# A change to a kernel

A Trainium2 kernel in Tile. Each change is traced through the code before it is run; then its result is given, and at the end why.

## The inputs

From the reference program:

~~~python
D_MODEL = 2048
BATCH = 1
SEQ = 1024
DEPTH = 1
DEC_BATCH = 1
DEC_SEQ = 512
PAST_LEN = 128
MIX_WIDTH = D_MODEL
HEAD_DIM = 128
ATTN_WIDTH = MIX_WIDTH // 2
N_HEADS = ATTN_WIDTH // HEAD_DIM
N_KV = 2
GROUP = N_HEADS // N_KV
KV_WIDTH = N_KV * HEAD_DIM
WINDOW = 128
BLOCK = 128
ROPE_THETA = 10000.0
GMLP_WIDTH = MIX_WIDTH - ATTN_WIDTH
GMLP_HEAD_DIM = 128
N_GMLP_HEADS = GMLP_WIDTH // GMLP_HEAD_DIM
CHUNK = 128
PLE_DIM = 256
EPS = 1e-6
IN_SPLITS = (
    ATTN_WIDTH,
    ATTN_WIDTH + KV_WIDTH,
    ATTN_WIDTH + 2 * KV_WIDTH,
    2 * ATTN_WIDTH + 2 * KV_WIDTH,
    2 * ATTN_WIDTH + 2 * KV_WIDTH + GMLP_WIDTH,
    2 * ATTN_WIDTH + 2 * KV_WIDTH + 2 * GMLP_WIDTH,
)
IN_WIDTH = 2 * ATTN_WIDTH + 2 * KV_WIDTH + 3 * GMLP_WIDTH
kernel_name = "hymba_window_gqa_gmlp_sandwich_ple_encoder"
_drawn_inputs = setup_inputs
def setup_inputs(seed: int = 0) -> dict:
    key = jax.random.key(seed)
    ks = jax.random.split(key, 16)
    f = jnp.float32
    nrm = jax.random.normal
    return {
        "x_prompt": nrm(ks[0], (BATCH, SEQ, D_MODEL), f),
        "x_sample": nrm(ks[1], (DEC_BATCH, DEC_SEQ, D_MODEL), f),
        "p_prompt": nrm(ks[2], (DEPTH, BATCH, SEQ, PLE_DIM), f),
        "p_sample": nrm(ks[3], (DEPTH, DEC_BATCH, DEC_SEQ, PLE_DIM), f),
        "pre_norm_g": 1.0 + 0.05 * nrm(ks[4], (DEPTH, D_MODEL), f),
        "w_in": nrm(ks[5], (DEPTH, D_MODEL, IN_WIDTH), f) * D_MODEL ** -0.5,
        "attn_sink": 0.5 * nrm(ks[6], (DEPTH, N_HEADS), f),
        "gmlp_ln_g": 1.0 + 0.05 * nrm(ks[7], (DEPTH, GMLP_WIDTH), f),
        "gmlp_ln_b": 0.02 * nrm(ks[8], (DEPTH, GMLP_WIDTH), f),
        "gmlp_ws": nrm(ks[9], (DEPTH, N_GMLP_HEADS, CHUNK, CHUNK), f) * CHUNK ** -0.5,
        "gmlp_bs": 1.0 + 0.05 * nrm(ks[10], (DEPTH, N_GMLP_HEADS, CHUNK), f),
        "w_out": nrm(ks[11], (DEPTH, MIX_WIDTH, D_MODEL), f) * MIX_WIDTH ** -0.5,
        "post_norm_g": 1.0 + 0.05 * nrm(ks[12], (DEPTH, D_MODEL), f),
        "w_pe": nrm(ks[13], (DEPTH, PLE_DIM, D_MODEL), f) * PLE_DIM ** -0.5,
        "w_pg": nrm(ks[14], (DEPTH, D_MODEL, D_MODEL), f) * D_MODEL ** -0.5,
    }
def setup_inputs(seed=0):
    import zlib
    import numpy as np
    out = dict(_drawn_inputs(seed))
    spreads = {}
    factors = {'attn_sink': 8.0, 'gmlp_ln_b': 6.411}
    for name, (base, spread) in spreads.items():
        noise = np.random.default_rng([zlib.crc32(name.encode()), seed]).standard_normal(out[name].shape)
        drawn = base * np.exp(spread * noise) if base else spread * noise
        out[name] = __import__('jax').numpy.asarray(drawn.astype(out[name].dtype))
    for name, factor in factors.items():
        out[name] = (out[name] * factor).astype(out[name].dtype)
    return out
~~~

## The kernel

This version passes the check below.

~~~python
import heapq
from contextlib import ExitStack
import concourse.bass as bass
import concourse.tile as tile
from concourse import mybir
from concourse.masks import make_identity
from concourse._compat import with_exitstack
F32 = mybir.dt.float32
F32R = mybir.dt.float32r
AF = mybir.ActivationFunctionType
ALU = mybir.AluOpType
P = 128
D = 2048
KT = D // P
T = 512
NH = 8
EPS = 1e-6
SCALE = float(P) ** -0.5
TOK = 1536
HT = TOK // 2
CH = HT // 2
NB = TOK // P
HB = HT // P
ORDER = (3, 5, 7, 1, 4, 2, 6)
A_OF = {1: (1, (0, 0), (1, 1)), 2: (1, (1, 0), (1, 1)), 3: (0, (0, 0)), 4: (0, (1, 1)),
        5: (1, (0, 0), (0, 1)), 6: (-1, (1, 0), (0, 0)), 7: (-1, (0, 1), (1, 1))}
B_OF = {1: (1, (0, 0), (1, 1)), 2: (0, (0, 0)), 3: (-1, (0, 1), (1, 1)), 4: (-1, (1, 0), (0, 0)),
        5: (0, (1, 1)), 6: (1, (0, 0), (0, 1)), 7: (1, (1, 0), (1, 1))}
class Line:
    def __init__(self):
        self.now = 0.0
        self.jobs = []
        self.count = 0
    def spawn(self, gen, after=0.0):
        self.count += 1
        heapq.heappush(self.jobs, (self.now + after, self.count, gen))
    def _step(self):
        due, c, gen = heapq.heappop(self.jobs)
        self.now = max(self.now, due)
        try:
            wait = next(gen)
            heapq.heappush(self.jobs, (max(self.now - 1.5, due) + wait, c, gen))
        except StopIteration:
            pass
    def spend(self, us):
        self.now += us
    def run_due(self):
        while self.jobs and self.jobs[0][0] <= self.now:
            self._step()
    def until(self, done):
        while not done():
            self._step()
def lazy(make):
    yield from make()
def when(done):
    while not done():
        yield 0.5
@with_exitstack
def tile_encoder_layer(ctx: ExitStack, tc: tile.TileContext, xT, pT, wall, pre_g, post_g, sink,
                       ln_g, ln_b, wsT, bs, cos, sin, mask, out):
    nc = tc.nc
    const = ctx.enter_context(tc.tile_pool(name="const", bufs=1))
    ap_ = ctx.enter_context(tc.tile_pool(name="ap", bufs=8))
    arp = ctx.enter_context(tc.tile_pool(name="arp", bufs=8))
    wtp = ctx.enter_context(tc.tile_pool(name="wtp", bufs=3))
    wrp = ctx.enter_context(tc.tile_pool(name="wrp", bufs=4))
    cp = ctx.enter_context(tc.tile_pool(name="cp", bufs=16))
    wk = ctx.enter_context(tc.tile_pool(name="wk", bufs=6))
    s4p = ctx.enter_context(tc.tile_pool(name="s4p", bufs=5))
    pp = ctx.enter_context(tc.tile_pool(name="pp", bufs=4))
    small = ctx.enter_context(tc.tile_pool(name="small", bufs=2))
    psm = ctx.enter_context(tc.tile_pool(name="psm", bufs=2, space=bass.MemoryType.PSUM))
    pss = ctx.enter_context(tc.tile_pool(name="pss", bufs=4, space=bass.MemoryType.PSUM))
    dram = ctx.enter_context(tc.tile_pool(name="dram", bufs=1, space=bass.MemoryType.DRAM))
    E = mybir.EngineType
    ctx.enter_context(tc.manual_schedule(engines={E.PE, E.DVE, E.Activation, E.Pool, E.SP}))
    line = Line()
    def work(name):
        return wk.tile([P, HT], F32, tag="wk", name=name)
    def four(name, shape=None, dt=F32):
        return s4p.tile(shape or [P, 1024], dt, tag="s4", name=name)
    def spare(name, yes):
        return arp.tile([P, HT], F32, tag="ar", name=name) if yes else work(name)
    def banks(name):
        return psm.tile([P, 2, T], F32, tag="ps", name=name)
    def side(name):
        return pss.tile([P, T], F32, tag="sd", name=name)
    def scratch(name, shape):
        return dram.tile(shape, F32, tag=name, name=name)
    def load(dst, src):
        nc.sync.dma_start(out=dst, in_=src)
    store = load
    ident = const.tile([P, P], F32, tag="ident", name="ident")
    make_identity(nc, ident)
    ones = const.tile([P, P], F32, tag="ones", name="ones")
    nc.vector.memset(ones, 1.0)
    nhalf = const.tile([P, HB], F32, tag="nhalf", name="nhalf")
    nc.vector.memset(nhalf, -0.5)
    def add(eng, o, a, b):
        eng.tensor_tensor(out=o, in0=a, in1=b, op=ALU.add)
    def sub(eng, o, a, b):
        eng.tensor_tensor(out=o, in0=a, in1=b, op=ALU.subtract)
    def mul(eng, o, a, b):
        eng.tensor_tensor(out=o, in0=a, in1=b, op=ALU.mult)
    V, G = nc.vector, nc.gpsimd
    def split_to(src, hi, lo, us=1.2):
        nc.scalar.activation(hi, src, AF.Copy)
        yield us
        sub(V, lo, src, hi.bitcast(F32))
    def halves(t):
        return t.rearrange("p (c x) -> p c x", c=2)
    def mm3(ps, l, r, start, stop, us):
        nc.tensor.matmul(ps, lhsT=l[0], rhs=r[0], start=start, stop=False)
        nc.tensor.matmul(ps, lhsT=l[0], rhs=r[1], start=False, stop=False)
        nc.tensor.matmul(ps, lhsT=l[1], rhs=r[0], start=False, stop=stop)
        line.spend(3 * us)
    def cols(c, n):
        return [("c", c + i) for i in range(n)]
    def grps(c, n, off=0):
        return [("g", c, off + i * P) for i in range(n)]
    w_k, w_v = grps(0, 2), grps(0, 2, 256)
    w_ga = cols(4, 4) + cols(12, 4)
    w_q = cols(8, 4) + cols(16, 4)
    w_u = cols(20, 4) + cols(36, 4)
    w_vg = grps(24, 4) + grps(28, 4)
    w_gg = cols(32, 4) + cols(40, 4)
    w_y = grps(44, 4) + cols(48, 12)
    w_pg = grps(62, 4) + cols(66, 12)
    C_PE = 60
    def load_w(dst, f, h):
        if f[0] == "c":
            load(dst, wall[f[1], :, h * 1024:(h + 1) * 1024])
            return
        for i in range(2):
            src = wall[f[1] + 2 * h + i].rearrange("p (k n) -> p k n", k=4)
            load(dst[:, i * 512:(i + 1) * 512].rearrange("p (k n) -> p k n", k=4),
                 src[:, :, f[2]:f[2] + P])
    class Sweep:
        def __init__(self, name, a, pairs, leave):
            self.name, self.a, self.pairs, self.leave = name, a, pairs, leave
            n = len(pairs)
            self.u, self.v = [None] * n, [None] * n
    weights, raw, operands, passes = {}, {}, {}, [0]
    def make_weights(j, sw, pr, i):
        nm = f"{sw.name}{pr}_{i}"
        sign, *quarters = B_OF[pr]
        rs = []
        for kh, n in quarters:
            r = wrp.tile([P, 1024], F32, tag="wr", name=f"wr{nm}_{n}{kh}")
            load_w(r, sw.pairs[i][n][0], kh)
            rs.append(r)
        yield 9.0
        if sign:
            (add if sign > 0 else sub)(G, rs[0], rs[0], rs[1])
            yield 3.5
        yield from when(lambda: passes[0] >= j - 2)
        w = wtp.tile([P, 2, 1024], F32R, tag="wt", name=f"wt{nm}")
        yield from split_to(rs[0], w[:, 0, :], w[:, 1, :])
        weights[j] = w
    def fetch_operand(s, sw, pr, k):
        nm = f"{sw.name}{pr}_{k}"
        sign, *quarters = A_OF[pr]
        rs = []
        for pool, tag, (th, kh) in zip((arp, wk), ("ar", "wk"), quarters):
            r = pool.tile([P, HT], F32, tag=tag, name=f"ar{nm}_{th}{kh}")
            load(r, sw.a[th][kh][k])
            rs.append(r)
        if sign:
            yield 9.0
            (add if sign > 0 else sub)(V, rs[0], rs[0], rs[1])
        raw[s, k] = rs[0]
    def split_operand(s, sw, pr, k):
        yield from when(lambda: (s, k) in raw)
        a = ap_.tile([P, 2, HT], F32R, tag="a", name=f"a{sw.name}{pr}_{k}")
        yield from split_to(raw.pop((s, k)), a[:, 0, :], a[:, 1, :], 1.0)
        operands[s, k] = a
    def leave_product(sw, pr, i, ps):
        nm = f"{sw.name}_{i}"
        p = ps[:, :, 0:CH]
        if pr == 3:
            sw.u[i] = cp.tile([P, HT], F32, tag="c", name=f"u{nm}")
            nc.scalar.activation(halves(sw.u[i]), p, AF.Copy)
            return
        if pr == 5:
            sw.v[i] = cp.tile([P, HT], F32, tag="c", name=f"v{nm}")
        u, v = halves(sw.u[i]), halves(sw.v[i])
        if pr == 7:
            sub(V, v, p, v)
            return
        if pr == 1:
            add(V, v, v, p)
            add(V, u, u, p)
            return
        n, h = {5: (1, 0), 4: (0, 0), 2: (0, 1), 6: (1, 1)}[pr]
        if pr == 5:
            nc.scalar.activation(v, p, AF.Copy)
            o = spare(f"o{nm}_{pr}", sw.name != "a" and i < 5)
            add(V, halves(o), u, p)
        elif pr == 4:
            o = spare(f"o{nm}_{pr}", i < 5)
            add(V, halves(o), v, p)
            nc.scalar.activation(v, p, AF.Copy)
        elif pr == 2:
            o = sw.v[i]
            add(V, v, v, p)
            sub(V, u, u, p)
        else:
            o = sw.u[i]
            add(V, u, u, p)
        yield 1.3
        yield from sw.leave(sw.pairs[i][n], h, o)
    def norm_job(acc, name, into):
        ps = side(f"ss_{name}")
        for t in range(HB):
            nc.tensor.matmul(ps[:, t:t + 1], lhsT=acc[:, t * P:(t + 1) * P], rhs=ones[:, 0:1],
                             start=True, stop=True)
        line.spend(0.5)
        yield 0.8
        col = small.tile([P, HB], F32, tag="rstd", name=f"rstd_{name}")
        V.tensor_scalar(out=col, in0=ps[:, 0:HB], scalar1=1.0 / D, scalar2=EPS,
                        op0=ALU.mult, op1=ALU.add)
        yield 0.4
        G.tensor_tensor(out=col, in0=col, in1=nhalf, op=ALU.pow)
        yield 2.0
        dg = work(f"dg_{name}")
        V.tensor_tensor(out=dg.rearrange("p (t q) -> p t q", t=HB),
                        in0=ident.unsqueeze(1).broadcast_to([P, HB, P]),
                        in1=col.unsqueeze(2).broadcast_to([P, HB, P]), op=ALU.mult)
        yield 2.0
        rb = four(f"rb_{name}")
        for c in range(2):
            ps = side(f"rb_{name}{c}")
            nc.tensor.matmul(ps[:, 0:CH], lhsT=ones, rhs=dg[:, c * CH:(c + 1) * CH], start=True, stop=True)
            line.spend(0.65)
            nc.scalar.activation(rb[:, c * CH:(c + 1) * CH], ps[:, 0:CH], AF.Copy)
        yield 0.8
        into.append(rb)
    def accumulate(acc, first, x, sq, eng):
        if first:
            nc.scalar.activation(acc[:, 0:HT], x, AF.Square)
            return
        nc.scalar.activation(sq, x, AF.Square)
        yield 1.2
        add(eng, acc[:, 0:HT], acc[:, 0:HT], sq)
    pre_sb = const.tile([P, KT], F32, tag="pre", name="pre_sb")
    pq, wpe, x0, x_acc, x_rb, x_sum = {}, {}, {}, [], [], [0, 0]
    def pe_operand(k, h):
        r = arp.tile([P, HT], F32, tag="ar", name=f"pr{k}_{h}")
        load(r, pT[k * P:(k + 1) * P, h * HT:(h + 1) * HT])
        yield 5.0
        a = ap_.tile([P, 2, HT], F32R, tag="a", name=f"pa{k}_{h}")
        yield from split_to(r, a[:, 0, :], a[:, 1, :], 1.0)
        pq[k, h] = a
    def pe_weights(i):
        r = wrp.tile([P, 1024], F32, tag="wr", name=f"wrpe{i}")
        load(r, wall[C_PE + i // 2, :, (i % 2) * 1024:(i % 2 + 1) * 1024])
        yield 4.5
        w = wtp.tile([P, 2, 1024], F32R, tag="wt", name=f"wtpe{i}")
        yield from split_to(r, w[:, 0, :], w[:, 1, :])
        wpe[i] = w
    def x0_tile(k):
        t = cp.tile([P, HT], F32, tag="c", name=f"x0_{k}")
        load(t, xT[k * P:(k + 1) * P, 0:HT])
        x0[k] = t
        yield 7.0 + 0.6 * k
        if k == 0:
            x_acc.append(four("accx0"))
        yield from accumulate(x_acc[0], k == 0, t, None if k == 0 else work(f"sq{k}"), G)
        x_sum[0] += 1
    def after(done, *gens):
        yield from when(done)
        for g in gens:
            line.spawn(g)
    post_sb = const.tile([P, KT], F32, tag="post", name="post_sb")
    sink_sb = const.tile([P, NH], F32, tag="sink", name="sink_sb")
    nsink = const.tile([P, NH], F32, tag="nsink", name="nsink")
    mask_sb = const.tile([P, 3 * P], F32, tag="mask", name="mask_sb")
    lng = const.tile([P, NH], F32, tag="lng", name="lng")
    lnb = const.tile([P, NH], F32, tag="lnb", name="lnb")
    tab = {}
    def load_late():
        load(post_sb, post_g)
        load(sink_sb, sink.partition_broadcast(P))
        load(mask_sb, mask)
        for t, src in ((lng, ln_g), (lnb, ln_b)):
            load(t, src.rearrange("o (h p) -> p (o h)", p=P))
        for nm, src in (("cos", cos), ("sin", sin)):
            tab[nm] = four(nm)
            load(tab[nm], src)
        yield 9.0
        V.tensor_scalar(out=nsink, in0=sink_sb, scalar1=-1.0, scalar2=None, op0=ALU.mult)
    pe_d = [[scratch(f"pe{j}_{h}", [P, HT]) for h in range(2)] for j in range(KT)]
    def leave_pe(j, h, ps):
        o = arp.tile([P, HT], F32, tag="ar", name=f"pe{j}_{h}")
        V.tensor_copy(out=halves(o), in_=ps[:, :, 0:CH])
        yield 1.6
        store(pe_d[j][h], o)
    line.spawn(pe_weights(0))
    for k in range(2):
        line.spawn(pe_operand(k, 0))
    for k in range(2):
        line.spawn(pe_operand(k, 1), 0.1)
    line.spawn(pe_weights(1), 0.2)
    line.run_due()
    line.spend(0.3)
    line.run_due()
    load(pre_sb, pre_g)
    for k in range(KT):
        line.spawn(x0_tile(k), 0.1)
    line.spawn(after(lambda: x_sum[0] == KT, lazy(lambda: norm_job(x_acc[0], "x0", x_rb))), 20.0)
    def embed():
        for j in range(16):
            line.until(lambda: j // 4 in wpe)
            if j in (1, 6):
                line.spawn(pe_weights(2 + j // 4))
            if j == 8:
                line.spawn(load_late())
            if j == 12:
                line.spawn(make_weights(1, *items[1]))
            w = wpe[j // 4]
            for h in range(2):
                line.until(lambda: (0, h) in pq and (1, h) in pq)
                ps = banks(f"pspe{j}_{h}")
                for k in range(2):
                    a = (j % 4) * 256 + k * P
                    for c in range(2):
                        mm3(ps[:, c, 0:CH], [w[:, s, a:a + P] for s in range(2)],
                            [pq[k, h][:, s, c * CH:(c + 1) * CH] for s in range(2)], k == 0, k == 1, 0.1733)
                    line.run_due()
                line.spawn(leave_pe(j, h, ps), 0.1)
    hn = [[[scratch(f"h{t}{q}_{k}", [P, HT]) for k in range(8)] for q in range(2)] for t in range(2)]
    def normed(t, k, rb):
        V.scalar_tensor_tensor(out=t, in0=t, scalar=pre_sb[:, k:k + 1], in1=rb[:, 0:HT],
                               op0=ALU.mult, op1=ALU.mult)
    def quarters(tile_of):
        return [[[tile_of(8 * q + k, t) for k in range(8)] for q in range(2)] for t in range(2)]
    a_x = quarters(lambda k, t: hn[t][k // 8][k % 8])
    embedded = []
    def first_operand(k):
        if k >= 4:
            yield from when(lambda: embedded)
        raw[0, k] = x0[k]
        yield from split_operand(0, sweeps[0], 3, k)
    def x0_normed():
        yield from when(lambda: x_rb)
        for k in range(KT):
            normed(x0[k], k, x_rb[0])
            if k < 8:
                line.spawn(first_operand(k), 1.3)
            yield 2.2
            store(hn[0][k // 8][k % 8], x0[k])
    q_d = [[scratch(f"q{g}_{h}", [4, P, HT]) for h in range(2)] for g in range(2)]
    k_d = [scratch(f"k{g}", [P, TOK]) for g in range(2)]
    v_d = [scratch(f"v{g}", [NB, P, P]) for g in range(2)]
    vg_d = [scratch(f"vg{h}", [HB, P, 1024]) for h in range(2)]
    gu_d = [[scratch(f"gu{i}_{h}", [P, HT]) for h in range(2)] for i in range(8)]
    gum_d = [[scratch(f"gum{i}_{h}", [P, HT]) for h in range(2)] for i in range(8)]
    at_d = [[scratch(f"at{g}_{h}", [4, P, HT]) for h in range(2)] for g in range(2)]
    m1 = [[scratch(f"ma{i}_{h}", [P, HT]) for h in range(2)] for i in range(8)]
    m2 = [[scratch(f"mm{i}_{h}", [P, HT]) for h in range(2)] for i in range(8)]
    y_d = [[scratch(f"y{k}_{h}", [P, HT]) for h in range(2)] for k in range(KT)]
    x2_d = [[scratch(f"x2{k}_{h}", [P, HT]) for h in range(2)] for k in range(KT)]
    y_acc, y_rb, y_sum = [None, None], [[], []], [0, 0]
    attended, mixed = set(), set()
    vg_left, qkv_left = [0, 0], [0]
    def rope(o, h, dst, name):
        b = work(f"rb{name}")
        segs = ((0, HT, 0),) if h == 0 else ((0, 256, HT), (256, HT, 0))
        for s, e, p in segs:
            c, sn = tab["cos"][:, p:p + e - s], tab["sin"][:, p:p + e - s]
            mul(V, b[0:64, s:e], o[64:128, s:e], sn[64:128])
            mul(V, b[64:128, s:e], o[0:64, s:e], sn[0:64])
            mul(G, o[:, s:e], o[:, s:e], c)
        yield 4.5
        add(G, o, o, b)
        yield 3.0
        store(dst, o)
        qkv_left[0] += 1
    def turned(o, name, dst, left, i):
        t = work(f"tn{name}")
        for c in range(2):
            ps = side(f"tn{name}{c}")
            for j in range(3):
                s = c * CH + j * P
                nc.tensor.transpose(ps[:, j * P:(j + 1) * P], o[:, s:s + P], ident)
            line.spend(0.33)
            nc.scalar.activation(t[:, c * CH:(c + 1) * CH], ps[:, 0:CH], AF.Copy)
        yield 2.5
        store(dst, t.rearrange("p (t d) -> p t d", t=HB))
        left[i] += 1
    come = {}
    def prepare(f, h, early):
        kind, i = f[1], f[2]
        nm = f"{kind}{i}_{h}"
        if kind == "ga":
            line.until(lambda: all((i // 4, n) in attended for n in range(h * HB, (h + 1) * HB)))
            t = come[kind, i, h] = spare(f"at{nm}", early)
            load(t, at_d[i // 4][h][i % 4])
        elif kind == "gg":
            line.until(lambda: all((h, c) in mixed for c in range(2)))
            t = come[kind, i, h] = spare(f"gm{nm}", early)
            load(t, gum_d[i][h])
        elif kind == "pg":
            t, x = come[kind, i, h] = spare(f"lp{nm}", early), four(f"lx{nm}")
            load(t, pe_d[i][h])
            load(x[:, 0:HT], x2_d[i][h])
    def leave(f, h, o):
        kind, i = f[1], f[2]
        nm = f"{kind}{i}_{h}"
        if kind == "q":
            yield from rope(o, h, q_d[i // 4][h][i % 4], nm)
        elif kind == "k":
            yield from rope(o, h, k_d[i][:, h * HT:(h + 1) * HT], nm)
        elif kind == "v":
            yield 3.0
            yield from turned(o, nm, v_d[i][h * HB:(h + 1) * HB].rearrange("t p d -> p t d"), qkv_left, 0)
        elif kind == "vg":
            nc.scalar.activation(o, o, AF.Gelu)
            yield 5.0
            yield from turned(o, nm, vg_d[h][:, :, i * P:(i + 1) * P].rearrange("t p d -> p t d"), vg_left, h)
        elif kind == "u":
            nc.scalar.activation(o, o, AF.Gelu)
            yield 1.8
            store(gu_d[i][h], o)
        elif kind in ("ga", "gg"):
            nc.scalar.activation(o, o, AF.Silu)
            yield 1.2
            mul(V, o, o, come.pop((kind, i, h)))
            yield 1.8
            store((m1 if kind == "ga" else m2)[i][h], o)
        elif kind == "y":
            if y_acc[h] is None:
                y_acc[h] = four(f"accy{h}")
                yield from accumulate(y_acc[h], True, o, None, V)
            else:
                yield from accumulate(y_acc[h], False, o, work(f"sqy{nm}"), V)
            y_sum[h] += 1
            store(y_d[i][h], o)
        elif kind == "pg":
            t, x = come.pop((kind, i, h))
            nc.scalar.activation(o, o, AF.Sigmoid)
            yield 1.2
            mul(V, o, o, t)
            yield 1.5
            add(G, o, o, x[:, 0:HT])
            yield 3.0
            store(out[i * P:(i + 1) * P, h * HT:(h + 1) * HT], o)
    def span_of(n):
        lo, hi = (0, 8) if n < 8 else (8, 12)
        return max(lo, n - 1), min(hi, n + 2)
    def attend_qk(g, n, into):
        b0, b1 = span_of(n)
        w = (b1 - b0) * P
        nm = f"{g}_{n}"
        h, off = n // HB, (n % HB) * P
        r = [work(f"aq{nm}"), work(f"ak{nm}")]
        load(r[0][:, 0:512].rearrange("p (i t) -> p i t", i=4),
             q_d[g][h][:, :, off:off + P].rearrange("i p t -> p i t"))
        load(r[1][:, 0:w], k_d[g][:, b0 * P:b1 * P])
        yield 9.0
        q = four(f"qs{nm}", [P, 2, 512], F32R)
        ks = four(f"ks{nm}", [P, 2, 512], F32R)
        nc.scalar.activation(q[:, 0, :], r[0][:, 0:512], AF.Copy)
        nc.scalar.activation(ks[:, 0, 0:w], r[1][:, 0:w], AF.Copy)
        yield 0.8
        sub(V, q[:, 1, :], r[0][:, 0:512], q[:, 0, :].bitcast(F32))
        yield 0.6
        sub(V, ks[:, 1, 0:w], r[1][:, 0:w], ks[:, 0, 0:w].bitcast(F32))
        yield 1.2
        into.append((q, ks))
    def attend_v(g, n, into):
        b0, b1 = span_of(n)
        w = (b1 - b0) * P
        nm = f"{g}_{n}"
        r = work(f"av{nm}")
        load(r[:, 0:w].rearrange("p (b d) -> p b d", b=b1 - b0), v_d[g][b0:b1].rearrange("b p d -> p b d"))
        yield 9.0
        vs = four(f"vs{nm}", [P, 2, 512], F32R)
        yield from split_to(r[:, 0:w], vs[:, 0, 0:w], vs[:, 1, 0:w], 0.8)
        yield 0.8
        into.append(vs)
    def attend(g, n, got):
        b0, b1 = span_of(n)
        m0 = (b0 - n + 1) * P
        nb = b1 - b0
        w = nb * P
        nm = f"{g}_{n}"
        h, off = n // HB, (n % HB) * P
        yield from when(lambda: got)
        q, ks = got.pop()
        mx = small.tile([P, 4], F32, tag="mx", name=f"mx{nm}")
        sm = small.tile([P, 4], F32, tag="sm", name=f"sm{nm}")
        es = small.tile([P, 4], F32, tag="es", name=f"es{nm}")
        gv = []
        line.spawn(attend_v(g, n, gv), 1.0)
        ss, ps_ = [], []
        def reduce(i):
            hd = 4 * g + i
            p = pp.tile([P, 3 * P], F32, tag="p", name=f"p{nm}_{i}")
            V.tensor_tensor_reduce(out=p[:, 0:w], in0=ss[i][:, 0:w], in1=mask_sb[:, m0:m0 + w],
                                   op0=ALU.add, op1=ALU.min, scale=-SCALE,
                                   scalar=nsink[:, hd:hd + 1], accum_out=mx[:, i:i + 1])
            ps_.append(p)
        def expo(i):
            nc.scalar.activation(ps_[i][:, 0:w], ps_[i][:, 0:w], AF.Exp, scale=-1.0, bias=mx[:, i:i + 1],
                                 accum_out=sm[:, i:i + 1])
        for i in range(6):
            if i < 4:
                ss.append(side(f"s{nm}_{i}"))
                mm3(ss[i][:, 0:w], [q[:, x, i * P:(i + 1) * P] for x in range(2)],
                    [ks[:, x, 0:w] for x in range(2)], True, True, w / 2400. + 0.0133)
            if 1 <= i < 5:
                reduce(i - 1)
            if i >= 2:
                expo(i - 2)
            yield 1.0
        add(V, es, mx, sink_sb[:, 4 * g:4 * g + 4])
        yield 0.3
        nc.scalar.activation(es, es, AF.Exp)
        yield 0.6
        add(V, sm, sm, es)
        V.reciprocal(out=sm, in_=sm)
        yield 0.6
        for i in range(4):
            nc.scalar.activation(ps_[i][:, 0:w], ps_[i][:, 0:w], AF.Copy, scale=sm[:, i:i + 1])
        yield 4.0
        pts = {}
        def turn(b):
            tp = side(f"t{nm}_{b}")
            for i in range(4):
                nc.tensor.transpose(tp[:, i * P:(i + 1) * P], ps_[i][:, b * P:(b + 1) * P], ident)
            line.spend(0.43)
            yield 0.4
            pt = pts[b] = four(f"pt{nm}_{b}", [P, 2, 512], F32R)
            yield from split_to(tp, pt[:, 0, :], pt[:, 1, :], 0.9)
        def weigh(b):
            mm3(o, [vs[:, x, b * P:(b + 1) * P] for x in range(2)],
                [pts[b][:, x, :] for x in range(2)], b == 0, b == nb - 1, 0.2266)
        yield from turn(0)
        yield from turn(1)
        yield from when(lambda: gv)
        vs = gv[0]
        yield 2.0
        o = side(f"o{nm}")
        weigh(0)
        if nb > 2:
            yield from turn(2)
            yield 2.0
        for b in range(1, nb):
            weigh(b)
        yield 0.8
        t = work(f"ao{nm}")
        nc.scalar.activation(t[:, 0:512], o, AF.Copy)
        yield 1.5
        store(at_d[g][h][:, :, off:off + P].rearrange("i p t -> p i t"),
              t[:, 0:512].rearrange("p (i t) -> p i t", i=4))
        attended.add((g, n))
    def attention(h):
        jobs = [(g, n) for n in range(h * HB, (h + 1) * HB) for g in range(2)]
        got = [[] for _ in jobs]
        line.spawn(attend_qk(*jobs[0], got[0]))
        yield 12.0
        for i, jb in enumerate(jobs):
            if i + 1 < len(jobs):
                line.spawn(attend_qk(*jobs[i + 1], got[i + 1]), 10.0)
            yield from attend(*jb, got[i])
    def mix_tables():
        tab["ws"], tab["bt"] = four("ws"), four("bt")
        load(tab["ws"], wsT)
        b = four("bs_b")
        load(b, bs.partition_broadcast(P))
        yield 9.0
        for j in range(2):
            ps = side(f"wsum{j}")
            nc.tensor.matmul(ps, lhsT=ones, rhs=tab["ws"][:, j * 512:(j + 1) * 512], start=True, stop=True)
            line.spend(0.87)
            yield 1.0
            for i in range(4):
                hd = 4 * j + i
                s = slice(hd * P, (hd + 1) * P)
                V.scalar_tensor_tensor(out=tab["bt"][:, s], in0=ps[:, i * P:(i + 1) * P],
                                       scalar=lnb[:, hd:hd + 1], in1=b[:, s], op0=ALU.mult, op1=ALU.add)
    def mixing(h, c):
        vn = []
        for t in range(3):
            z = four(f"vn{h}{c}{t}")
            load(z, vg_d[h][3 * c + t])
            vn.append(z)
        yield 7.0
        nm = f"{h}{c}"
        mv = small.tile([P, 3, 2], F32, tag="mv", name=f"mv{nm}")
        rv = small.tile([P, 3], F32, tag="rv", name=f"rv{nm}")
        for t, z in enumerate(vn):
            sb = small.tile([P, 2, 6], F32, tag="st", name=f"st{nm}{t}")
            for hf in range(2):
                V.bn_stats(out=sb[:, hf, :], in_=z[:, hf * 512:(hf + 1) * 512])
            V.bn_aggr(out=mv[:, t, :], in_=sb)
            V.tensor_scalar(out=rv[:, t:t + 1], in0=mv[:, t, 1:2], scalar1=EPS, scalar2=None, op0=ALU.add)
            yield 1.8
        G.tensor_tensor(out=rv, in0=rv, in1=nhalf[:, 0:3], op=ALU.pow)
        yield 2.0
        for t, z in enumerate(vn):
            V.tensor_scalar(out=z, in0=z, scalar1=mv[:, t, 0:1], scalar2=rv[:, t:t + 1],
                            op0=ALU.subtract, op1=ALU.mult)
            yield 1.2
        for hd in range(8):
            line.spawn(mix_head(h, c, hd, vn))
            yield 5.0
        yield from when(lambda: mix_count.get((h, c)) == 8)
        mixed.add((h, c))
    mix_count = {}
    def mix_head(h, c, hd, vn):
        s = slice(hd * P, (hd + 1) * P)
        g = pp.tile([P, 3 * P], F32, tag="p", name=f"gm{h}{c}{hd}")
        load(g, gu_d[hd][h][:, c * CH:(c + 1) * CH])
        yield 7.0
        ps = side(f"mx{h}{c}{hd}")
        for t in range(3):
            nc.tensor.matmul(ps[:, t * P:(t + 1) * P], lhsT=vn[t][:, s], rhs=tab["ws"][:, s],
                             start=True, stop=True)
        line.spend(0.66)
        yield 0.5
        m = pp.tile([P, 3 * P], F32, tag="p", name=f"mx{h}{c}{hd}")
        V.scalar_tensor_tensor(out=m.rearrange("p (t q) -> p t q", t=3),
                               in0=ps[:, 0:CH].rearrange("p (t q) -> p t q", t=3),
                               scalar=lng[:, hd:hd + 1],
                               in1=tab["bt"][:, s].unsqueeze(1).broadcast_to([P, 3, P]),
                               op0=ALU.mult, op1=ALU.add)
        yield 0.9
        mul(V, m, m, g)
        yield 1.5
        store(gum_d[hd][h][:, c * CH:(c + 1) * CH], m)
        mix_count[h, c] = mix_count.get((h, c), 0) + 1
    def small_jobs():
        yield from when(lambda: qkv_left[0] == 24)
        yield from attention(0)
        yield from mix_tables()
        for h in range(2):
            yield from when(lambda: vg_left[h] == 8)
            for c in range(2):
                yield from mixing(h, c)
        yield from attention(1)
    def tagged(ws, kind):
        return [(w, kind, i) for i, w in enumerate(ws)]
    tk, tv, tq = tagged(w_k, "k"), tagged(w_v, "v"), tagged(w_q, "q")
    tvg, tu = tagged(w_vg, "vg"), tagged(w_u, "u")
    tga, tgg = tagged(w_ga, "ga"), tagged(w_gg, "gg")
    ty, tpg = tagged(w_y, "y"), tagged(w_pg, "pg")
    vgu = list(zip(tvg, tu))
    m_ = [m1, m2]
    a_y = quarters(lambda k, t: m_[k // 8][k % 8][t])
    a_p = quarters(lambda k, t: x2_d[k][t])
    sweeps = [
        Sweep("a", a_x, [tuple(tk), tuple(tv)] + [tuple(tq[2 * i:2 * i + 2]) for i in range(4)] + vgu[0:2], leave),
        Sweep("b", a_x, vgu[2:8], leave),
        Sweep("c", a_x, list(zip(tgg, tga)), leave),
        Sweep("y", a_y, [(ty[i], ty[i + 8]) for i in range(8)], leave),
        Sweep("p", a_p, [(tpg[i], tpg[i + 8]) for i in range(8)], leave),
    ]
    todo = {}
    def along(name, pr, i, gen, after=0.0):
        todo.setdefault((name, pr, i), []).append((gen, after))
    def x1_squares(k):
        t = work(f"x1_{k}")
        load(t, xT[k * P:(k + 1) * P, HT:TOK])
        yield 9.0
        if k == 0:
            x_acc.append(four("accx1"))
        yield from accumulate(x_acc[1], k == 0, t, t, G)
        x_sum[1] += 1
        if x_sum[1] == KT:
            line.spawn(norm_job(x_acc[1], "x1", x_rb), 2.5)
    def x1_normed(k):
        t = work(f"xb{k}") if k < 12 else cp.tile([P, HT], F32, tag="c", name=f"xb{k}")
        load(t, xT[k * P:(k + 1) * P, HT:TOK])
        if k >= 8:
            r = arp.tile([P, HT], F32, tag="ar", name=f"ara7_{k - 8}")
            load(r, a_x[0][1][k - 8])
        yield 9.0
        yield from when(lambda: len(x_rb) > 1)
        normed(t, k, x_rb[1])
        yield 1.4
        if k >= 8:
            sub(V, r, r, t)
            raw[2, k - 8] = r
        store(hn[1][k // 8][k % 8], t)
    for k in range(KT):
        along("a", 3, k // 2, x1_squares(k), 4.0 * (k % 2))
    for k in range(8):
        along("a", 5, 2 + (k + 4) % 8 // 2, x1_normed(8 + k), 4.0 * (k % 2))
        along("a", 1, k, x1_normed(k))
    def x2_tile(k, h, direct=None):
        y = four(f"y{k}_{h}")
        x = work(f"x{k}_{h}") if direct is None else arp.tile([P, HT], F32, tag="ar", name=f"x{k}_{h}")
        load(y[:, 0:HT], y_d[k][h])
        load(x, xT[k * P:(k + 1) * P, h * HT:(h + 1) * HT])
        yield 9.0
        yield from when(lambda: y_rb[h])
        V.scalar_tensor_tensor(out=y[:, 0:HT], in0=y[:, 0:HT], scalar=post_sb[:, k:k + 1],
                               in1=y_rb[h][0][:, 0:HT], op0=ALU.mult, op1=ALU.mult)
        yield 2.0
        add(V, x, x, y[:, 0:HT])
        if direct is not None:
            raw[direct, k] = x
        yield 1.8
        store(x2_d[k][h], x)
    S_P = 4 * len(ORDER)
    for h in range(2):
        name = ("y", 2, 0) if h == 0 else ("p", 3, 0)
        along(*name, after(lambda h=h: y_sum[h] == KT, lazy(lambda h=h: norm_job(y_acc[h], f"y{h}", y_rb[h]))), 1.0)
    for k in range(8):
        along("y", 2, 1 + k * 7 // 8, x2_tile(8 + k, 0), 2.0)
        along("y", 6, k, x2_tile(k, 0, S_P))
        along("p", 3, 1 + k * 7 // 8, x2_tile(8 + k, 1), 2.0)
        along("p", 1, k, x2_tile(k, 1))
    segs = [(sw, pr) for sw in sweeps for pr in ORDER]
    items = [(sw, pr, i) for sw, pr in segs for i in range(len(sw.pairs))]
    made_along = {(0, k) for k in range(8)} | {(2, k) for k in range(8)} | {(S_P, k) for k in range(8)}
    line.spawn(make_weights(0, *items[0]), 34.0)
    line.spawn(x0_normed(), 25.0)
    embed()
    pq.clear()
    embedded.append(True)
    line.spawn(make_weights(2, *items[2]))
    j = 0
    for s, (sw, pr) in enumerate(segs):
        n = len(sw.pairs)
        out_of = {5: (1, 0), 4: (0, 0), 2: (0, 1), 6: (1, 1)}.get(pr)
        for i in range(n):
            if j + 3 < len(items):
                line.spawn(make_weights(j + 3, *items[j + 3]), 1.5)
            if out_of:
                prepare(sw.pairs[i][out_of[0]], out_of[1], 0 < i < 3)
            for gen, due in todo.get((sw.name, pr, i), ()):
                line.spawn(gen, due)
            for k in range(8):
                if s + 1 < len(segs) and k * n // 8 == i and (s + 1, k) not in made_along:
                    line.spawn(fetch_operand(s + 1, *segs[s + 1], k), 0.6 + 4.0 * (k * n % 8 >= 4))
            line.run_due()
            line.until(lambda: j in weights)
            w = weights.pop(j)
            ps = banks(f"ps{sw.name}{pr}_{i}")
            for k in range(8):
                line.until(lambda: (s, k) in operands)
                a = operands[s, k]
                for c in range(2):
                    mm3(ps[:, c, 0:CH], [w[:, x, k * P:(k + 1) * P] for x in range(2)],
                        [a[:, x, c * CH:(c + 1) * CH] for x in range(2)], k == 0, k == 7, 0.1733)
                    line.run_due()
                if i == n - 1:
                    del operands[s, k], a
                    if s + 1 < len(segs):
                        line.spawn(split_operand(s + 1, *segs[s + 1], k), 0.2)
                line.run_due()
            line.spawn(leave_product(sw, pr, i, ps), 0.2)
            del w, ps
            j += 1
            passes[0] = j
        if pr == ORDER[-1] and sw.name == "a":
            line.spawn(small_jobs())
    line.until(lambda: not line.jobs)
def _columns(w):
    n = w.shape[1] // P
    return w.reshape(KT, P, n, P).transpose(2, 1, 0, 3).reshape(n, P, KT * P)
def _groups(w):
    n = w.shape[1] // T
    return w.reshape(4, 4, P, n, T).transpose(3, 0, 2, 1, 4).reshape(4 * n, P, 4 * T)
def kernel(**inputs):
    import numpy as np
    import concourse.bacc as _bacc
    from concourse.bass_utils import run_bass_kernel_spmd as _run
    a = {k: np.asarray(v) for k, v in inputs.items()}
    xT = np.ascontiguousarray(np.concatenate([a["x_prompt"][0], a["x_sample"][0]], 0).T)
    pT = np.ascontiguousarray(np.concatenate([a["p_prompt"][0, 0], a["p_sample"][0, 0]], 0).T)
    w_in, w_out, w_pe, w_pg = a["w_in"][0], a["w_out"][0], a["w_pe"][0], a["w_pg"][0]
    q, ga = _columns(w_in[:, 0:1024]), _columns(w_in[:, 1536:2560])
    u, gg = _columns(w_in[:, 2560:3584]), _columns(w_in[:, 4608:5632])
    parts = [_groups(w_in[:, 1024:1536]), ga[0:4], q[0:4], ga[4:8], q[4:8], u[0:4],
             _groups(w_in[:, 3584:4608]), gg[0:4], u[4:8], gg[4:8]]
    parts += [_groups(w_out[:, 0:512]), _columns(w_out[:, 512:])]
    parts.append(w_pe.reshape(2, P, 2, 8, P).transpose(2, 1, 3, 0, 4).reshape(2, P, 2048))
    parts += [_groups(w_pg[:, 0:512]), _columns(w_pg[:, 512:])]
    wall = np.ascontiguousarray(np.concatenate(parts, 0))
    e = np.arange(0, P, 2, dtype=np.float32) / np.float32(P)
    inv = (np.float32(1.0) / (10000.0 ** e.astype(np.float64)).astype(np.float32)).astype(np.float32)
    ang = (np.arange(1024, dtype=np.float32)[None, :] * inv[:, None]).astype(np.float64)
    c, s = np.cos(ang).astype(np.float32), np.sin(ang).astype(np.float32)
    cos = np.ascontiguousarray(np.concatenate([c, c], 0))
    sin = np.ascontiguousarray(np.concatenate([s, -s], 0))
    d = np.arange(P)[:, None] + P - np.arange(3 * P)[None, :]
    mask = np.where(np.abs(d) <= P, 0.0, -1e30).astype(np.float32)
    cn = np.ascontiguousarray
    arrays = {
        "xT": xT, "pT": pT, "wall": wall,
        "pre_g": cn(a["pre_norm_g"][0].reshape(KT, P).T),
        "post_g": cn(a["post_norm_g"][0].reshape(KT, P).T),
        "sink": cn(a["attn_sink"][0].reshape(1, NH)),
        "ln_g": cn(a["gmlp_ln_g"][0].reshape(1, 1024)),
        "ln_b": cn(a["gmlp_ln_b"][0].reshape(1, 1024)),
        "wsT": cn(a["gmlp_ws"][0].transpose(2, 0, 1).reshape(P, NH * P)),
        "bs": cn(a["gmlp_bs"][0].reshape(1, NH * P)),
        "cos": cos, "sin": sin, "mask": mask,
    }
    nc = _bacc.Bacc("TRN2", target_bir_lowering=False, num_devices=1)
    args = [nc.dram_tensor(n, v.shape, F32, kind="ExternalInput").ap() for n, v in arrays.items()]
    args.append(nc.dram_tensor("outT", (D, 3 * T), F32, kind="ExternalOutput").ap())
    with tile.TileContext(nc, schedule_with_timeline_sim=True) as tc:
        tile_encoder_layer(tc, *args)
    r = _run(nc, [arrays], core_ids=[0])
    o = np.asarray(r.results[0]["outT"]).T
    return cn(o[0:1024])[None], cn(o[1024:1536])[None]
~~~

## The check

Each version is built for the chip and then run in the instruction-level simulator with its race detector on. The run must end, and the outputs must be finite and agree with the reference within bounds. A version can fail by a data race, a semaphore race, a deadlock, NaN or inf, wrong values, a read of memory that it has not written, or a refusal by the build. The simulator fills memory that was never written with NaN and refuses most reads of bytes that still belong to an earlier tile. Tile gives a tile its slot at its first write; tiles of one tag take their slots in the order in which the code first writes them, while other ready work may be reordered; a deadlock over slots is found when the kernel is built.

## Change 1, to the kernel above

~~~diff
--- before.py
+++ after.py
@@ -21,6 +21,8 @@
 CH = HT // 2
 NB = TOK // P
 HB = HT // P
+FETCH = {"a": (0, 0, 1, 2, 3, 3, 4, 5), "b": (0, 0, 1, 1, 2, 2, 3, 3), "c": (0, 1, 2, 3, 4, 5, 6, 7),
+         "y": (0, 0, 1, 2, 3, 3, 4, 5), "p": (0, 0, 1, 2, 3, 3, 4, 5)}
 ORDER = (3, 5, 7, 1, 4, 2, 6)
 A_OF = {1: (1, (0, 0), (1, 1)), 2: (1, (1, 0), (1, 1)), 3: (0, (0, 0)), 4: (0, (1, 1)),
         5: (1, (0, 0), (0, 1)), 6: (-1, (1, 0), (0, 0)), 7: (-1, (0, 1), (1, 1))}
@@ -159,6 +161,8 @@
         weights[j] = w
     def fetch_operand(s, sw, pr, k):
         nm = f"{sw.name}{pr}_{k}"
+        if s == 1:
+            yield from when(lambda: x_stored[0] > 8 + k)
         sign, *quarters = A_OF[pr]
         rs = []
         for pool, tag, (th, kh) in zip((arp, wk), ("ar", "wk"), quarters):
@@ -194,10 +198,10 @@
         n, h = {5: (1, 0), 4: (0, 0), 2: (0, 1), 6: (1, 1)}[pr]
         if pr == 5:
             nc.scalar.activation(v, p, AF.Copy)
-            o = spare(f"o{nm}_{pr}", sw.name != "a" and i < 5)
+            o = spare(f"o{nm}_{pr}", i < {"a": 0, "c": 5}.get(sw.name, 3))
             add(V, halves(o), u, p)
         elif pr == 4:
-            o = spare(f"o{nm}_{pr}", i < 5)
+            o = spare(f"o{nm}_{pr}", i < {"a": 2, "c": 5}.get(sw.name, 3))
             add(V, halves(o), v, p)
             nc.scalar.activation(v, p, AF.Copy)
         elif pr == 2:
@@ -221,12 +225,12 @@
                         op0=ALU.mult, op1=ALU.add)
         yield 0.4
         G.tensor_tensor(out=col, in0=col, in1=nhalf, op=ALU.pow)
-        yield 2.0
+        yield 2.5
         dg = work(f"dg_{name}")
         V.tensor_tensor(out=dg.rearrange("p (t q) -> p t q", t=HB),
                         in0=ident.unsqueeze(1).broadcast_to([P, HB, P]),
                         in1=col.unsqueeze(2).broadcast_to([P, HB, P]), op=ALU.mult)
-        yield 2.0
+        yield 4.0
         rb = four(f"rb_{name}")
         for c in range(2):
             ps = side(f"rb_{name}{c}")
@@ -247,25 +251,32 @@
     def pe_operand(k, h):
         r = arp.tile([P, HT], F32, tag="ar", name=f"pr{k}_{h}")
         load(r, pT[k * P:(k + 1) * P, h * HT:(h + 1) * HT])
-        yield 5.0
+        yield 4.2 + 1.1 * k + 0.5 * h
         a = ap_.tile([P, 2, HT], F32R, tag="a", name=f"pa{k}_{h}")
         yield from split_to(r, a[:, 0, :], a[:, 1, :], 1.0)
         pq[k, h] = a
     def pe_weights(i):
         r = wrp.tile([P, 1024], F32, tag="wr", name=f"wrpe{i}")
-        load(r, wall[C_PE + i // 2, :, (i % 2) * 1024:(i % 2 + 1) * 1024])
-        yield 4.5
         w = wtp.tile([P, 2, 1024], F32R, tag="wt", name=f"wtpe{i}")
-        yield from split_to(r, w[:, 0, :], w[:, 1, :])
-        wpe[i] = w
+        src = wall[C_PE + i // 2, :, (i % 2) * 1024:(i % 2 + 1) * 1024]
+        cuts = ((0, 256), (256, 1024)) if i == 0 else ((0, 1024),)
+        for s, e in cuts:
+            load(r[:, s:e], src[:, s:e])
+        yield 3.6 if i == 0 else 8.0
+        for s, e in cuts:
+            yield from split_to(r[:, s:e], w[:, 0, s:e], w[:, 1, s:e], 0.5 if e == 256 else 1.2)
+            wpe[i] = w
+            if e == 256:
+                yield 2.5
     def x0_tile(k):
         t = cp.tile([P, HT], F32, tag="c", name=f"x0_{k}")
         load(t, xT[k * P:(k + 1) * P, 0:HT])
         x0[k] = t
-        yield 7.0 + 0.6 * k
+        yield 7.0 + 1.2 * k
         if k == 0:
             x_acc.append(four("accx0"))
-        yield from accumulate(x_acc[0], k == 0, t, None if k == 0 else work(f"sq{k}"), G)
+        yield from accumulate(x_acc[0], k == 0, t, None if k == 0 else work(f"sq{k}"), V)
+        yield 1.5
         x_sum[0] += 1
     def after(done, *gens):
         yield from when(done)
@@ -295,9 +306,9 @@
         V.tensor_copy(out=halves(o), in_=ps[:, :, 0:CH])
         yield 1.6
         store(pe_d[j][h], o)
+    line.spawn(pe_operand(0, 0))
     line.spawn(pe_weights(0))
-    for k in range(2):
-        line.spawn(pe_operand(k, 0))
+    line.spawn(pe_operand(1, 0))
     for k in range(2):
         line.spawn(pe_operand(k, 1), 0.1)
     line.spawn(pe_weights(1), 0.2)
@@ -335,7 +346,7 @@
     def quarters(tile_of):
         return [[[tile_of(8 * q + k, t) for k in range(8)] for q in range(2)] for t in range(2)]
     a_x = quarters(lambda k, t: hn[t][k // 8][k % 8])
-    embedded = []
+    embedded, x_stored = [], [0]
     def first_operand(k):
         if k >= 4:
             yield from when(lambda: embedded)
@@ -349,6 +360,7 @@
                 line.spawn(first_operand(k), 1.3)
             yield 2.2
             store(hn[0][k // 8][k % 8], x0[k])
+            x_stored[0] += 1
     q_d = [[scratch(f"q{g}_{h}", [4, P, HT]) for h in range(2)] for g in range(2)]
     k_d = [scratch(f"k{g}", [P, TOK]) for g in range(2)]
     v_d = [scratch(f"v{g}", [NB, P, P]) for g in range(2)]
@@ -412,11 +424,11 @@
         elif kind == "k":
             yield from rope(o, h, k_d[i][:, h * HT:(h + 1) * HT], nm)
         elif kind == "v":
-            yield 3.0
+            yield 6.0
             yield from turned(o, nm, v_d[i][h * HB:(h + 1) * HB].rearrange("t p d -> p t d"), qkv_left, 0)
         elif kind == "vg":
             nc.scalar.activation(o, o, AF.Gelu)
-            yield 5.0
+            yield 6.5
             yield from turned(o, nm, vg_d[h][:, :, i * P:(i + 1) * P].rearrange("t p d -> p t d"), vg_left, h)
         elif kind == "u":
             nc.scalar.activation(o, o, AF.Gelu)
@@ -434,8 +446,9 @@
                 yield from accumulate(y_acc[h], True, o, None, V)
             else:
                 yield from accumulate(y_acc[h], False, o, work(f"sqy{nm}"), V)
+            store(y_d[i][h], o)
+            yield 6.0
             y_sum[h] += 1
-            store(y_d[i][h], o)
         elif kind == "pg":
             t, x = come.pop((kind, i, h))
             nc.scalar.activation(o, o, AF.Sigmoid)
@@ -466,7 +479,7 @@
         sub(V, q[:, 1, :], r[0][:, 0:512], q[:, 0, :].bitcast(F32))
         yield 0.6
         sub(V, ks[:, 1, 0:w], r[1][:, 0:w], ks[:, 0, 0:w].bitcast(F32))
-        yield 1.2
+        yield 3.0
         into.append((q, ks))
     def attend_v(g, n, into):
         b0, b1 = span_of(n)
@@ -523,7 +536,7 @@
         yield 0.6
         for i in range(4):
             nc.scalar.activation(ps_[i][:, 0:w], ps_[i][:, 0:w], AF.Copy, scale=sm[:, i:i + 1])
-        yield 4.0
+        yield 4.6
         pts = {}
         def turn(b):
             tp = side(f"t{nm}_{b}")
@@ -562,7 +575,7 @@
         yield 12.0
         for i, jb in enumerate(jobs):
             if i + 1 < len(jobs):
-                line.spawn(attend_qk(*jobs[i + 1], got[i + 1]), 10.0)
+                line.spawn(attend_qk(*jobs[i + 1], got[i + 1]), 8.5)
             yield from attend(*jb, got[i])
     def mix_tables():
         tab["ws"], tab["bt"] = four("ws"), four("bt")
@@ -669,7 +682,7 @@
         yield from accumulate(x_acc[1], k == 0, t, t, G)
         x_sum[1] += 1
         if x_sum[1] == KT:
-            line.spawn(norm_job(x_acc[1], "x1", x_rb), 2.5)
+            line.spawn(norm_job(x_acc[1], "x1", x_rb), 7.0)
     def x1_normed(k):
         t = work(f"xb{k}") if k < 12 else cp.tile([P, HT], F32, tag="c", name=f"xb{k}")
         load(t, xT[k * P:(k + 1) * P, HT:TOK])
@@ -689,6 +702,15 @@
     for k in range(8):
         along("a", 5, 2 + (k + 4) % 8 // 2, x1_normed(8 + k), 4.0 * (k % 2))
         along("a", 1, k, x1_normed(k))
+    def leave_last(sw, i, ps, c):
+        (_, kind, f), o, cc = sw.pairs[i][1], sw.u[i], slice(c * CH, (c + 1) * CH)
+        t, x = come[kind, f, 1]
+        add(V, o[:, cc], o[:, cc], ps[:, c, 0:CH])
+        nc.scalar.activation(o[:, cc], o[:, cc], AF.Sigmoid)
+        yield 1.0
+        mul(V, o[:, cc], o[:, cc], t[:, cc])
+        add(V, o[:, cc], o[:, cc], x[:, cc])
+        store(out[f * P:(f + 1) * P, HT + c * CH:HT + (c + 1) * CH], o[:, cc])
     def x2_tile(k, h, direct=None):
         y = four(f"y{k}_{h}")
         x = work(f"x{k}_{h}") if direct is None else arp.tile([P, HT], F32, tag="ar", name=f"x{k}_{h}")
@@ -730,30 +752,34 @@
             if j + 3 < len(items):
                 line.spawn(make_weights(j + 3, *items[j + 3]), 1.5)
             if out_of:
-                prepare(sw.pairs[i][out_of[0]], out_of[1], 0 < i < 3)
+                prepare(sw.pairs[i][out_of[0]], out_of[1], 0 < i < {"c": 3}.get(sw.name, 2))
             for gen, due in todo.get((sw.name, pr, i), ()):
                 line.spawn(gen, due)
             for k in range(8):
-                if s + 1 < len(segs) and k * n // 8 == i and (s + 1, k) not in made_along:
-                    line.spawn(fetch_operand(s + 1, *segs[s + 1], k), 0.6 + 4.0 * (k * n % 8 >= 4))
+                if s + 1 < len(segs) and FETCH[sw.name][k] == i and (s + 1, k) not in made_along:
+                    line.spawn(fetch_operand(s + 1, *segs[s + 1], k), 0.6 + 4.0 * (FETCH[sw.name][:k].count(i)))
             line.run_due()
             line.until(lambda: j in weights)
             w = weights.pop(j)
             ps = banks(f"ps{sw.name}{pr}_{i}")
-            for k in range(8):
+            last = j == len(items) - 1
+            steps = [(k, c) for k in range(8) for c in range(2)]
+            for k, c in sorted(steps, key=lambda x: x[::-1]) if last else steps:
                 line.until(lambda: (s, k) in operands)
                 a = operands[s, k]
-                for c in range(2):
-                    mm3(ps[:, c, 0:CH], [w[:, x, k * P:(k + 1) * P] for x in range(2)],
-                        [a[:, x, c * CH:(c + 1) * CH] for x in range(2)], k == 0, k == 7, 0.1733)
-                    line.run_due()
-                if i == n - 1:
+                mm3(ps[:, c, 0:CH], [w[:, x, k * P:(k + 1) * P] for x in range(2)],
+                    [a[:, x, c * CH:(c + 1) * CH] for x in range(2)], k == 0, k == 7, 0.1733)
+                line.run_due()
+                if last and k == 7:
+                    line.spawn(leave_last(sw, i, ps, c), 0.2)
+                if i == n - 1 and c == 1:
                     del operands[s, k], a
                     if s + 1 < len(segs):
                         line.spawn(split_operand(s + 1, *segs[s + 1], k), 0.2)
                 line.run_due()
-            line.spawn(leave_product(sw, pr, i, ps), 0.2)
-            del w, ps
+            if not last:
+                line.spawn(leave_product(sw, pr, i, ps), 0.2)
+            del w
             j += 1
             passes[0] = j
         if pr == ORDER[-1] and sw.name == "a":
~~~

### Trace

1. The diff, in order.
   - `FETCH` replaces the `k * n // 8` schedule and delays.
   - `fetch_operand` gains a gate for `s == 1` on `x_stored`.
   - `leave_product` uses fewer `ar` spares in sweeps a, b, y and p, so more `wk`.
   - `norm_job` yields grow.
   - `pe_operand` yields change. `pe_weights(0)` loads and splits in two cuts.
   - `x0_tile` accumulates on Vector and counts later. Spawn order of the first jobs changes.
   - `x_stored` is added.
   - `v`, `vg`, `y` leave delays change, and the `y_sum` increment moves after the store.
   - Attention delays change (1.2→3.0, 4.0→4.6, 10.0→8.5). The x1 norm spawn moves to 7.0.
   - `leave_last` is new. `prepare` takes early spares only at i=1, except in c.
   - The matmul loop is flattened, the last item runs column-half by column-half, and `del ps` goes.

2. `pe_weights(0)`: `wpe[i] = w` is set after the cut 0:256, before 256:1024 is written. Can a matmul read the rest too early? Jobs on `Line`: the first copy is at 3.6, the subtract and `wpe[0]` at 4.1, the second cut due at 6.6. `embed` then waits for `pq[0,0]` (5.2) and `pq[1,0]` (4.2+1.1+1.0 = 6.3). At j=0, `a` is 0 or 128, so columns 0..255 only. After k=0 the clock is 7.34 and `run_due` emits the second copy; its subtract is due at 7.8 and is emitted after k=1 at 8.38. j=1 starts near 10.5. The tile is fully written by then.

3. `wt` has 3 slots. First writes: wtpe0 3.6, wtpe1 8.2, wtpe2 about 18.5, wtpe3 about 39 (wtpe0 was last read at j=3), w0 about 47 (wtpe1 last read at j=7, about 40), w1 about 69, after j=11. The longer 8.0 yield does not swap any pair.

4. x0 chain: k=15 squares at 0.4+7+18 = 25.4 and counts at about 28.1. The norm takes 0.8+0.4+2.5+4.0+0.8, so `x_rb` comes near 37, and 16 steps of 2.2 end near 73, about when `embed` ends. `fetch_operand(1,k)` reads `hn[0][0][k]` and `hn[0][1][k]`; `x_stored > 8 + k` means store number 8+k was emitted, exactly the later of the two. The counter follows `store(...)`. No unwritten DRAM is read.

5. Later DRAM reads. pr 7 operands are still made along. pr 1 reads `hn[1][1][k]`, stored in the pr 5 segment by about 57 of 66 µs. pr 2 reads `hn[1][0][k]`, made in pr 1; only k=7 slips about 2 µs into pr 4, and k=7 is fetched at i=5. Sound.

6. FETCH indices: a, c, y and p have 8 items, with maxima 5, 7, 5, 5. b has 6 items, maximum 3. Every k appears once, so no operand goes missing.

7. `wk` has 6 slots. In segment 0, x1 squares live 10.2 µs at 4 µs spacing (3 live). Fetch partners live 9 µs; at 8.9 these are k0, k1, k2 (3 live), and at 33.9 k4, k5, k6. Total 6 both times, which fits exactly. In pr 4 of a at 33.9: o2, k4, k5, k6, o3, five.

8. `ar` has 8 slots; b, pr 4. `o` for i=2 is a spare from T3+0.2 until its transposes near T3+8.0. Fetch k=7 loads at T3+4.6 with k0..k6 held: a ninth tile. Is that a cycle? The blocked instruction is a DMA on the sync queue. The release comes from transposes emitted about 3.4 µs later, after matmuls whose weights and operands were loaded much earlier; any load behind the blocked one has its consumer emitted 7 to 9 µs after it. So the queue stalls but nothing loops. The old schedule had the same shape (k=7 at 42.2, o4 held to about 48). A spare written by Vector with all eight held by operands still to be split would be fatal, but the last spare, i=2, is written when about six operands are held.

9. `wk` in b with attention. At cycle offset 8.5–10.8, `aq`, `ak` and `av` overlap (3). Attention PE time stretches an item to about 11 µs. At T3+8 in pr 4 the turned tile would join k6 and k7, six in all; but the twelve attends end around the start of pr 4, and mixing takes no `wk`. In pr 5 `o3` meets k7 and three attention tiles: five.

10. `s4` has 5 slots. The next `q`, `ks` are written at cycle 17.5 instead of 19. Then `vs`, pt1, pt2, `q`, `ks` are live, five, since `weigh(0)` at 16.7 is emitted before `turn(2)`. If `q` moves ahead of `weigh(0)`, the set is `vs`, pt0, pt1, `q`, `ks`: again five, and pt2 still follows `weigh(0)`. It holds in both orders.

11. `y`: the store precedes `yield 6.0` and the increment, so the y norm starts near 9 µs into y pr 2 or p pr 3 and finishes near 18. `x2_tile` needs it at 19.3 and has a `when`. `s4` at 18.6 holds accy1, rb, y8, y9, y10: five. `wk` peaks at five.

12. Last item. `sorted(... x[::-1])` gives all k for c=0, then c=1; start and stop remain per c, and each c is its own 2 KiB bank of `[P, 2, T]`. `leave_last` for c=0 reads bank 0 while PE writes bank 1. The Trainium skill's PSUM page says different banks do not collide. For pr 6, `u + p` is half h=1 of `pairs[i][1]`, as in `leave_product`. `come["pg", 15, 1]` was filled by `prepare`. Columns `HT + c*CH` match. Vector reads one PSUM input, output SBUF: legal. Sigmoid precedes the multiply by `t` and the add of `x`, as before.

13. `del operands[s, k], a` runs at c==1, after both halves in either order. Keeping `ps` bound until the next `banks` call does not delay a write. Harmless.

14. Numerics: moving adds from GpSimd to Vector keeps fp32.

15. No fault was found. The riskiest accesses are the early-published `wpe[0]`, closed by the subtract due at 7.8 before j=1, and exact-fit slot counts in `wk` and `s4`. What remains is a slot deadlock from clock drift that hand counts miss. The forecast is a pass.

Verdict before the run: it passes the check (chance of passing: 82 in 100).

### Result

The version deadlocked.

~~~text
DeadlockException: Deadlock detected!
Tile oc_7_4_13362 (needed by I-13363, InstTensorTensor from kernel.py::102) is waiting for a slot of tag 'wk' of pool 'wk' (bufs=6); all of that tag's slots are held by ak1_11_13343, aq1_11_13342, arc2_7_11_13250, av0_11_13252, gmgg0_1_13355, gmgg7_0_13231.
If the tiles on a line above must be live at the same time, raise bufs= for their tag or give some of them another tag.
  line 833, in kernel: with tile.TileContext(nc, schedule_with_timeline_sim=True) as tc:
~~~

## Trying a fix

The message says that `oc_7_4`, written by the Vector `add` of `leave_product` (sweep c, pr 4, i=7), finds all six `wk` slots held. `gmgg7_0` waits for the multiply behind that add. `gmgg0_1` was taken by `prepare` at the start of pr 2. `arc2_7` was loaded at 0.6 in item 7 and is added only 9.0 later. `aq1_11`, `ak1_11` and `av0_11` are released by later Vector subtracts. Vector therefore waits on itself. The change from 10.0 to 8.5 widened the nominal overlap of `av` with the next `aq`, `ak` from 0.8 to 2.3; step 9 counted attention only in b. A repair must give this add a slot without a later Vector release. By then the splits in item 7 have freed most `ar` tiles, so `ar` suits and the new timing stays.

~~~diff
--- before.py
+++ after.py
@@ -202,5 +202,5 @@
             add(V, halves(o), u, p)
         elif pr == 4:
-            o = spare(f"o{nm}_{pr}", i < {"a": 2, "c": 5}.get(sw.name, 3))
+            o = spare(f"o{nm}_{pr}", i < {"a": 2, "c": 5}.get(sw.name, 3) or (sw.name == "c" and i == 7))
             add(V, halves(o), v, p)
             nc.scalar.activation(v, p, AF.Copy)
~~~

The add of `oc_7_4` takes an `ar` slot. Operands k0 to about k5 were split during item 7, so about two or three of eight are held, and the tile is stored before many pr 6 operands arrive. `wk` then holds six without a seventh on Vector. The emission order is unchanged, so earlier code behaves as before. Only attention job (1, 11) remains. The risk is a later deadlock in y or p that this one hid; hand counts there reach six at most. Chance of passing: 77 in 100.

The patched version passed the check.

The run confirms that the patched version builds and passes the check; it was not run on a chip. It does not test 8.5 alone as the trigger. The patch cures the fault and keeps the new timing, at the price of one `ar` slot. Items 5 and 6 of pr 4 and 5 to 7 of pr 5 in c still use `wk`. "Only attention job (1, 11) remains" is false: (0, 11), owner of `av0_11`, is unfinished too.

## Why change 1 failed

Under this kernel's `tc.manual_schedule` Vector runs its instructions in the order written, so an add that waits for a slot must not need a release by an instruction behind it. The rule that decides is therefore that at least one holder of the tag is freed by work that does not wait for the add in any way, for example through the data or by standing behind it in Vector's queue.

In c the old fetch formula, spare thresholds and `prepare` rule gave the same tiles. The shorter overlap of attention tiles and the old phases likely kept item 7's add apart from that moment.

On a chip. The build stops while the instructions are being ordered, so no program exists and nothing reaches a chip.

The trace in hindsight. No step visited `attention(1)` beside sweep c. Step 6 passed the c row, "maxima 5, 7, 5, 5", by index and never asked which slots k=7 holds across the segment boundary.

The printed code gives the sum: three attention tiles, one fetch partner from `yield 9.0` against 8.3 of the item's own matmuls, and two `come` tiles, because `prepare` runs before the pending leave job. That is six, and `o` is the seventh. Sweep b was safer because `prepare` does nothing for its kinds.

Step 10 examined the move from 10.0 to 8.5 for `s4` only. Step 9 took its overlap of `aq`, `ak` and `av` into the `wk` count, but only beside sweep b. Step 15 named a slot deadlock but put it down to clock drift, while `wk` in c had not been counted.

To carry over. When a change shifts when background jobs load tiles of a shared tag, count that tag in every sweep the job can overlap, at segment boundaries too, including tiles prefetched for the next item. Where all slots can be held under `tc.manual_schedule`, check that at least one holder is freed by work that does not wait for the waiting instruction in any way, for example through the data or by standing, in any listed engine's queue, behind it or behind an instruction that depends on it.
